# A change to a kernel

A Trainium2 kernel in raw Bass. Each change is traced through the code before it is run; then its result is given, and at the end why.

## The inputs

From the reference program:

~~~python
D_MODEL = 1024
BATCH = 1
SEQ = 256
DEPTH = 2
DEC_BATCH = 8
DEC_SEQ = 4
PAST_LEN = 1024
PAGE_SIZE = 128
HG_HEADS = 4
HG_DIM = 128
HG_WIDTH = HG_HEADS * HG_DIM
SSM_HEADS = 8
SSM_HEAD_DIM = 64
SSM_WIDTH = SSM_HEADS * SSM_HEAD_DIM
SSM_GROUPS = 2
SSM_STATE = 128
SSM_CONV = 4
SSM_CONV_DIM = SSM_WIDTH + 2 * SSM_GROUPS * SSM_STATE
ATT_WINDOWS = (128, 512, 2048)
ATT_DILATIONS = (1, 4, 16)
ATT_N_GROUPS = 3
ATT_HEADS = 4
ATT_HEAD_DIM = 64
ATT_WIDTH = ATT_HEADS * ATT_HEAD_DIM
ATT_KEYS = 128
ATT_BLOCK = 128
ATT_SCALE = ATT_HEAD_DIM ** -0.5
SCAN_CHUNK = 64
OFF_HG = 0
OFF_SSM = OFF_HG + 4 * HG_WIDTH
OFF_ATT = OFF_SSM + SSM_WIDTH + SSM_CONV_DIM + SSM_HEADS
OFF_GATE = OFF_ATT + ATT_N_GROUPS * 3 * ATT_WIDTH
N_IN = OFF_GATE + 3 * D_MODEL
D_FF = 11 * D_MODEL // 4
N_EXPERTS = 8
TOP_K = 2
D_FF_EXPERT = 7 * D_MODEL // 2
N_DENSE = (DEPTH + 1) // 2
N_MOE = DEPTH // 2
EPS = 1e-6
kernel_name = 'hybrid_hgrn2_ssd_dilated_decoder_step'
~~~

The reference program's inputs, by name, type and shape:

~~~text
x_prompt: float32 [1, 256, 1024]
x_sample: float32 [8, 4, 1024]
state_hgrn: float32 [2, 8, 4, 128, 128]
state_ssm: float32 [2, 8, 8, 64, 128]
state_conv: float32 [2, 8, 3, 1024]
cache_kv_w128: float32 [2, 8, 128, 2, 4, 64]
cache_kv_w512: float32 [2, 8, 512, 2, 4, 64]
cache_kv_w2048: float32 [2, 8, 1024, 2, 4, 64]
w_in: float32 [2, 1024, 8968]
mix_norm: float32 [2, 1024]
hgrn_lb_logits: float32 [2, 512]
hgrn_norm: float32 [2, 128]
ssm_conv_w: float32 [2, 4, 1024]
ssm_conv_b: float32 [2, 1024]
ssm_dt_bias: float32 [2, 8]
ssm_a_log: float32 [2, 8]
ssm_d: float32 [2, 8]
ssm_norm: float32 [2, 512]
att_q_norm: float32 [2, 3, 64]
att_k_norm: float32 [2, 3, 64]
w_out_hgrn: float32 [2, 512, 1024]
w_out_ssm: float32 [2, 512, 1024]
w_out_att: float32 [2, 256, 1024]
w_o: float32 [2, 1024, 1024]
ffn_norm: float32 [2, 1024]
w_ffn_up: float32 [1, 1024, 5632]
w_ffn_down: float32 [1, 2816, 1024]
w_router: float32 [1, 1024, 8]
w_moe_up: float32 [1, 8, 1024, 7168]
w_moe_down: float32 [1, 8, 3584, 1024]
~~~

## The kernel

This version passes the check below. Parts that the changes do not touch are left out, as marked.

~~~python
from contextlib import ExitStack
import concourse.bass as bass
from concourse import mybir
F32 = mybir.dt.float32
I32 = mybir.dt.int32
U32 = mybir.dt.uint32
ALU = mybir.AluOpType
ACT = mybir.ActivationFunctionType
AX = mybir.AxisListType
P = 128
D = 1024
KT = D // P
TP, DB, DS = 256, 8, 4
TS = DB * DS
T = TP + TS
DEPTH = 2
# ... lines 17 to 20 left out
NEXP = 8
# ... lines 22 to 32 left out
BLK = [(0, 128), (128, 128), (256, 32)]
# ... lines 34 to 41 left out
CAP = 96
TT = CAP // 32
FA, FB = 512, 384
V_MIX, V_FFN, V_CW, V_CB, V_SN, V_HN, V_LB, V_QN, V_KN, V_N = 0, 8, 16, 48, 56, 60, 61, 65, 68, 71
# ... lines 46 to 52 left out
NS_MIX = NS_HG + NS_SSM + NS_AG + NS_OUT + NS_WO
NS_DUP, NS_DDN = NDT, 2 * KT
# ... lines 55 to 61 stand in the diff
    vexp_ready=4, s0_scaled=4, hg_osq=1, hg_rstd=1, hg_done=1,
    conv_done=1, conv_exp=1, xs_ready=1, conv_tail=1, z_exp=1, z_gated=1,
    dt_neg=1, dt_log=1, dt_cum=1, dt_exp=1, dt_ready=1,
    w_exp=8, w_ready=8, bexp_ready=2, h0_scaled=4, ep_ready=4,
    ssm_y=1, ssm_ysq=1, ssm_rstd=1, ssm_done=1,
# ... lines 67 to 72 stand in the diff
                   w_out_att, w_o, ffn_norm, w_ffn_up, w_ffn_down, w_router, w_moe_up, w_moe_down,
                   y_prompt, y_sample, p_hgrn, p_ssm, p_conv, p_kv128, p_kv512, p_kv2048,
                   s_hgrn, s_ssm, s_conv, s_kv128, s_kv512, s_kv2048):
    ctx = ExitStack()
    with ctx:
        def sb(name, shape, dt=F32):
            return ctx.enter_context(nc.sbuf_tensor(name, shape, dt))
        def sem(name):
            return ctx.enter_context(nc.semaphore(name))
        mem = sb("mem", [P, 18816 + 16384 + RING * SLAB])
        arena = mem[:, 0:18816]
# ... lines 84 to 86 left out
        xT = sb("xT", [P, KT, T])
        hflat = sb("hflat", [P, KT * T])
        hT = hflat[:, :].rearrange("p (k t) -> p k t", k=KT)
        MOE0 = 11136
        eslot = [mem[:, MOE0 + i * ESLAB:MOE0 + (i + 1) * ESLAB] for i in range(MRING)]
        def view(base, at, *shape):
            n = 1
            for s in shape:
                n *= s
            v = base[:, at:at + n]
            if len(shape) == 2:
                v = v.rearrange("p (a b) -> p a b", a=shape[0])
            elif len(shape) == 3:
                v = v.rearrange("p (a b c) -> p a b c", a=shape[0], b=shape[1])
            return v
# ... lines 102 to 160 left out
        pTn = view(arena, 9216 + 9 * P, AG, P)
        om = [view(arena, 9216 + 12 * P + 512 * i, 2, 256) for i in range(2)]
# ... lines 163 to 188 stand in the diff
        rstd = arena[:, 10836:10836 + T]
        assert 10836 + T <= MOE0
        sc = [view(arena, 16128, 1, 384), view(arena, 16512, 2, 384)]
        PT = [view(arena, 17280, 1, 384), view(arena, 17664, 2, 384)]
        ident = sb("ident", [P, P])
        ones = sb("ones", [P, P])
        pairs = sb("pairs", [P, P])
        lmask = sb("lmask", [P, 7, P])
        causal = sb("causal", [P, P])
# ... lines 198 to 206 left out
        iota = sb("iota", [P, P])
        dts = sb("dts", [SH, 5, T])
        vecs = sb("vecs", [P, DEPTH, V_N])
# ... lines 210 to 212 left out
        dskip = sb("dskip", [P, DEPTH, 4])
        ep = sb("ep", [P, 4, TS])
        col = sb("col", [P, 40])
# ... lines 216 to 225 stand in the diff
        bank_filled = [sem(f"bank_filled{i}") for i in range(8)]
        bank_drained = [sem(f"bank_drained{i}") for i in range(8)]
        slab_in = [sem(f"slab_in{i}") for i in range(RING)]
        st_out = sem("st_out")
        ident_ready, consts_ready, vecs_in, x_in = map(sem, ("ident_ready", "consts_ready", "vecs_in", "x_in"))
        lb_ready, wdt_in, cstate_in, stored = map(sem, ("lb_ready", "wdt_in", "cstate_in", "stored"))
        s0_in = [sem(f"s0_in{i}") for i in range(2)]
        h0_in = [sem(f"h0_in{i}") for i in range(2)]
        conv_out = [0] * DEPTH
        v_used, up_exp, a_ready, lb_exp = map(
            sem, ("v_used", "up_exp", "a_ready", "lb_exp"))
        stores = [0]
        k_in = [sem(f"k_in{i}") for i in range(5)]
        k_used, om_used = sem("k_used"), sem("om_used")
        act_order, dve_order, pool_order = sem("act_order"), sem("dve_order"), sem("pool_order")
        jobs, fills = {}, [0] * 8
        def job(key, b):
            assert key not in jobs, key
            jobs[key] = (b, fills[b])
            fills[b] += 1
# ... lines 246 to 255 left out
        def plan_mixer(L):
# ... lines 257 to 347 left out
            job(("oT", L), 4)
            for k in range(4):
                job(("oP", L, k), k)
            for m in range(KT):
# ... lines 352 to 357 stand in the diff
                for t in range(2):
                    acc_job(("up", L, s, t))
# ... lines 360 to 364 left out
        for L in range(DEPTH):
            job(("vecs", L), 4)
        for L in range(DEPTH):
            job(("dskip", L), 4)
        for L in range(DEPTH):
# ... lines 370 to 382 stand in the diff
        def filled(key):
            b, n = jobs[key]
            return bank_filled[b], n + 1
        def drained(key):
            b, n = jobs[key]
            return bank_drained[b], n + 1
        def psum(key):
            return bank[jobs[key][0]]
        KEY_BUFFER = [0, 1, 2, 0, 1, 2, 0, 1]
        VALUE_BUFFER = [2, 0, 1, 3, 4, 2, 0, 1]
        def cache_buffer(which, b):
            return (VALUE_BUFFER if which else KEY_BUFFER)[b]
        def cache_in(L, which, b):
            order = KEY_BUFFER + VALUE_BUFFER
# ... lines 397 to 405 left out
        slabs = []
# ... lines 407 to 433 left out
        for L in range(DEPTH):
# ... lines 435 to 440 left out
        def load_rounds(eng):
# ... lines 442 to 455 stand in the diff
            loop_raised[name] += 1
            return loop_signals[name], 1
        def expert(r, e):
            return r * NEXP + e
        def advance(eng, *names):
            for name in names:
                eng.sem_inc(loop_signals[name], LOOP[name])
# ... lines 463 to 470 left out
        slab_here = [sem(f"slab_here{i}") for i in range(MRING)]
# ... lines 472 to 483 left out
        def _(sp):
            issued = [0]
            def weights_until(n_end):
                for n in range(issued[0], n_end):
                    if n >= RING:
                        sp.wait_ge(*filled(last_use[n - RING]))
                    for c0, src in slabs[n]:
                        k, w = src.shape[1], src.shape[2]
                        sp.dma_start(slot[n % RING][:, c0:c0 + k * w].rearrange("p (k n) -> p k n", k=k),
                                     src).then_inc(slab_in[n % RING], 16)
                issued[0] = max(issued[0], n_end)
# ... lines 495 to 514 left out
            for L in range(DEPTH):
                vr = arena[:, 3 * D + P * L:3 * D + P * L + P]
                rows = [(V_MIX, mix_norm[L].rearrange("(a p) -> a p", p=P)),
# ... lines 518 to 530 left out
            for L in range(DEPTH):
# ... lines 532 to 610 left out
                for g, dst in enumerate((s_kv128, s_kv512, s_kv2048)):
                    store(dst[L].rearrange("b i two h d -> (b i) (two h d)"), kvtok[0:TS, 2, g, :])
# ... lines 613 to 621 stand in the diff
            with sp.Fori(0, nr) as r:
                for e in range(NEXP):
                    it = expert(r, e)
                    for n, (kind, k0, nk) in enumerate(eslabs):
# ... lines 626 to 642 left out
            sp.wait_ge(st_out, 16 * 2 * DEPTH)
            for i in range(2):
                sp.wait_ge(s0_in[i], 16 * 4 * DEPTH)
                sp.wait_ge(h0_in[i], 16 * 4 * DEPTH)
        @block.gpsimd
        def _(pool):
            count = [0]
            def step(ins):
                count[0] += 1
                ins.then_inc(pool_order, 1)
                pool.wait_ge(pool_order, count[0])
            def say(ins, name, L, k=1):
                ins.then_inc(*up(name))
                pool.wait_ge(*at(name, L, k))
# ... lines 657 to 755 left out
        def _(pe):
# ... lines 757 to 759 left out
            new_h = [None]
            def open_bank(key):
                b, n = jobs[key]
                assert opened[b] == n, key
                opened[b] += 1
                if n > 0:
                    pe.wait_ge(bank_drained[b], n)
                return bank[b]
            def close_bank(ins, key):
                ins.then_inc(bank_filled[jobs[key][0]], 1)
            def put(out, lhsT, rhs, start=True, stop=True):
                return mm(out, lhsT, rhs, start=start, stop=stop, skip_group_check=True)
            def turn(out, in_):
                k, m = in_.shape
                if m == P:
                    return nc.tensor.transpose(out, in_, ident[0:k, 0:k])
                return put(out, in_, ident[0:k, 0:k])
# ... lines 777 to 780 left out
            def contract(key, w, c0, nk, src, width=P):
                acc = open_bank(key)
# ... lines 783 to 790 stand in the diff
                for _ in products:
                    pass
            def proj_tile(L, t):
# ... lines 794 to 797 left out
                acc = open_bank(key)
# ... lines 799 to 805 stand in the diff
                        close_bank(ins, key)
                        n_slab[0] += t % 2
                    yield
            def proj_slab(L, keys, nk, src):
                w = take_slab(nk, P * len(keys))
                for i, key in enumerate(keys):
                    close_bank(contract(key, w, P * i, nk, src), key)
                n_slab[0] += 1
            def mean_over_features(L, which):
# ... lines 815 to 821 stand in the diff
                t0, n = BLK[blk]
                acc = open_bank(key)
                for i, m in enumerate(tiles):
                    ins = turn(acc[0:n, P * i:P * i + P], src[:, m, t0:t0 + n])
                    if i == len(tiles) - 1:
                        close_bank(ins, key)
                    yield
# ... lines 829 to 1131 left out
            def sample_scores(L, pair):
# ... lines 1133 to 1140 left out
                for g in (1, 2, 0):
                    for x in range(4):
                        kt_, p, rows = KTr[(2 * pair + x // 2) % 3], x % 2, slice(32 * x, 32 * x + 32)
# ... lines 1144 to 1182 left out
            def sample_new_values(L):
                oT = open_bank(("oT", L))
# ... lines 1185 to 1212 left out
            def sample_heads(L, pair):
                oT = psum(("oT", L))
# ... lines 1215 to 1223 left out
            def mixer(L):
# ... lines 1225 to 1273 left out
                pe.wait_ge(*drained(("oT", L)))
                n_slab[0] += 4
                proj_slab(L, [("out", L, 2, m) for m in range(KT)], 2, yall[:, 8:10, :])
                for s in range(NS_WO):
                    w = take_slab(KT, 256)
                    for i in range(2):
                        key = ("wo", L, 2 * s + i)
                        acc = open_bank(key)
                        for k in range(KT):
                            if s == 0 and i == 0:
# ... lines 1284 to 1293 stand in the diff
                        key = ("up", L, s, t)
                        close_bank(contract(key, w[:, KT * t:KT * t + KT, :], 0, KT, hT), key)
                    n_slab[0] += 1
                h = NDT // 2
                for m in range(KT):
                    acc = open_bank(("down", L, m))
                    for half in range(2):
                        w = take_slab(h, P)
                        for k in range(h):
                            if m == 0:
                                pe.wait_ge(*drained(("up", L, half * h + k, 1)))
# ... lines 1305 to 1317 left out
            pe.wait_ge(vecs_in, 16 * 14 * DEPTH)
# ... lines 1319 to 1329 left out
            for L in range(DEPTH):
                mixer(L)
                if L == 0:
# ... lines 1333 to 1369 stand in the diff
                        m = 4 * half + i
                        for b in range(3):
                            ins = put(bank[gate_bank[half]][:, CAP * i:CAP * i + CAP], htok[:, b, P * m:P * m + P],
                                      Pm[:, b, :], b == 0, b == 2)
                    ins.then_inc(*lup("m_gathered"))
            scatter_bank = up_bank + y_bank[0:1]
            def scatter(it, j):
                if j == 0:
                    pe.wait_ge(*lat("m_weights", it, TT))
                    pe.wait_ge(*lat("m_hid", it, 2 * TT))
                    pe.wait_ge(*lat("m_y", it, 2))
                for b in range(TT):
                    for q in range(4):
                        if j == 1 and b == 0:
                            pe.wait_ge(*lat("m_added", it, q + 1))
# ... lines 1385 to 1387 left out
                        if b == TT - 1:
                            ins.then_inc(*lup("m_scattered"))
            with pe.Fori(0, nr) as r:
                gather(expert(r, 0))
                for e in range(NEXP):
# ... lines 1393 to 1405 left out
                    def slab_down(n):
# ... lines 1407 to 1420 left out
                        ins.then_inc(*lup("m_slab"))
                    def turn_hidden(part):
                        ex, n, at0 = (exA, 4, 0) if part == "A" else (exB, 3, 4)
                        for i in range(n):
                            if i == 0:
                                pe.wait_ge(*lat("m_hid", it, TT * (1 if part == "A" else 2)))
# ... lines 1427 to 1429 left out
                            ins.then_inc(*lup("m_hidden"))
                    pe.wait_ge(*lat("m_hg", it, 2))
                    for n in range(4):
                        slab_product(n, gate_bank)
# ... lines 1434 to 1439 stand in the diff
                                    ins = turn(bank[up_bank[b]][:, t0:t0 + nt], Pc[0:nt, tb, b, :])
                            ins.then_inc(*lup("m_turned"))
                    pe.wait_ge(*lat("m_weights", it, TT))
                    for n in range(4, 8):
                        slab_product(n, up_bank)
                    pe.wait_ge(*lat("m_gated", it, TT))
                    for n in range(8, 11):
                        slab_product(n, gate_bank)
                        if n == 8:
                            pe.wait_ge(*lat("m_added", it - 1, 8))
                            turn_hidden("A")
                    pe.wait_ge(*lat("m_hidT", it, 3))
                    for n in range(11, 14):
                        slab_product(n, up_bank)
                    pe.wait_ge(*lat("m_hidT", it, 4))
                    for n in range(14, 21):
# ... lines 1456 to 1460 left out
                        if n == 17:
                            pe.wait_ge(*lat("m_hidT", it, 7))
# ... lines 1463 to 1465 left out
            pe.wait_ge(*lat("m_added", expert(nr - 1, NEXP - 1), 8))
# ... lines 1467 to 1470 left out
        def _(act):
            count = [0]
            def step(ins):
                count[0] += 1
                ins.then_inc(act_order, 1)
                act.wait_ge(act_order, count[0])
# ... lines 1477 to 1482 stand in the diff
            def fn(out, in_, f, **kw):
                return nc.scalar.activation(out, in_, f, **kw)
            def copy_out(out, key, src):
                act.wait_ge(*filled(key))
                empty(fn(out, src, ACT.Copy), key)
# ... lines 1488 to 1490 left out
            def features_mean(L, which):
                for half in range(2):
                    if L > 0 and which == 0:
                        act.wait_ge(*drained(("down", L - 1, 4 * half + 3)))
# ... lines 1495 to 1505 stand in the diff
                say(fn(dist[:, :, 0:w], dist[:, :, 0:w], ACT.Exp), "lvl_decay", L, i + 1)
# ... lines 1507 to 1713 left out
            def dense(L):
                features_mean(L, 1)
                for s in range(NS_DUP):
# ... lines 1717 to 1721 left out
                    fn(e, psum(key)[:, 0:T], ACT.Tanh, scale=0.5).then_inc(up_exp, 1)
# ... lines 1723 to 1745 left out
            for L in range(DEPTH):
# ... lines 1747 to 1763 stand in the diff
                for half in range(2):
                    act.wait_ge(*lat("m_gathered", it, half + 1))
                    fn(hg[:, 4 * half:4 * half + 4, :], bank[half][:, 0:4 * CAP].rearrange("p (a b) -> p a b", a=4),
                       ACT.Copy).then_inc(*lup("m_hg"))
            with act.Fori(0, nr) as r:
                gathered_out(expert(r, 0))
                for e in range(NEXP):
                    it = expert(r, e)
                    def gate_exp(part):
                        ex, f, n = (exA, FA, done_after["gA"]) if part == "A" else (exB, FB, done_after["gB"])
                        act.wait_ge(*lat("m_slab", it, n))
                        for b in range(TT):
                            fn(ex[:, b, :], bank[b][:, 0:f], ACT.Tanh, scale=0.5).then_inc(*lup("m_exp"))
                    def hidden_out(part):
                        n, at0 = (4, 0) if part == "A" else (3, 4)
                        for i in range(n):
                            act.wait_ge(*lat("m_hidden", it, at0 + i + 1))
                            fn(hidT[:, at0 + i, :, :].rearrange("p b c -> p (b c)"), bank[3 + i][:, 0:TT * P], ACT.Copy
                               ).then_inc(*lup("m_hidT"))
                    act.wait_ge(*lat("m_turned", it, 1))
                    for b in range(TT):
                        fn(Cm[:, b, :], bank[3 + b][:, 0:T], ACT.Copy).then_inc(*lup("m_weights"))
# ... lines 1786 to 1801 left out
        def _(dve):
            count = [0]
            ve = nc.vector
            def step(ins):
                count[0] += 1
                ins.then_inc(dve_order, 1)
                dve.wait_ge(dve_order, count[0])
            def say(ins, name, L, k=1):
                ins.then_inc(*up(name))
                dve.wait_ge(*at(name, L, k))
            def empty(ins, key):
                ins.then_inc(bank_drained[jobs[key][0]], 1)
                dve.wait_ge(*drained(key))
            def tt(out, a, b, op):
                return ve.tensor_tensor(out, a, b, op)
            def sigmoid_times(out, tanh, b):
                return ve.scalar_tensor_tensor(out, tanh, 1.0, b, ALU.add, ALU.mult)
            def halved(out, a, b, op):
                return ve.scalar_tensor_tensor(out, a, 0.5, b, ALU.mult, op)
# ... lines 1821 to 1832 stand in the diff
                dve.wait_ge(*at("hg_exp", L, 2))
# ... lines 1834 to 2122 left out
            def mixer(L):
# ... lines 2124 to 2173 left out
                for m in range(4, KT):
                    gated(1, m)
# ... lines 2176 to 2181 stand in the diff
                    say(tt(gates[:, m, :], gates[:, m, :], gates[:, 16 + m, :], ALU.add), "mixed_ready", L, m + 1)
                for m in range(KT):
# ... lines 2184 to 2189 stand in the diff
                    e = ffe[s % 4]
                    dve.wait_ge(up_exp, s + 1)
                    key = ("up", L, s, 0)
# ... lines 2193 to 2248 left out
            for L in range(DEPTH):
                dve.wait_ge(*drained(("vecs", L)))
# ... lines 2251 to 2264 left out
            step(tt(lb[:, 1, 0, :], s4, lbe[:, 0, :], ALU.subtract))
            step(ve.tensor_scalar(lb[:, :, 1, :], lb[:, :, 0, :], -1.0, 1.0, ALU.mult, ALU.add))
            for L in range(DEPTH):
# ... lines 2268 to 2324 stand in the diff
                    for q in range(4):
                        m = 2 * q + j
                        dve.wait_ge(*lat("m_scattered", it, 4 * j + q + 1))
                        tt(xT[:, m, :], xT[:, m, :], bank[3 + q][:, 0:T], ALU.add).then_inc(*lup("m_added"))
            with dve.Fori(0, nr) as r:
                order = [0]
# ... lines 2331 to 2343 stand in the diff
                                               .to_broadcast([n, TT, 4, 32]), comb[0:n, b, e:e + 1], None, ALU.mult)
                        if b < 2:
                            lstep(ins)
                    ins.then_inc(*lup("m_sel"))
                select(expert(r, 0), 0)
                for e in range(NEXP):
                    it = expert(r, e)
                    def gate(part):
                        ex, f, k0 = (exA, FA, 0) if part == "A" else (exB, FB, TT)
                        for b in range(TT):
                            x = ex[:, b, :]
                            dve.wait_ge(*lat("m_exp", it, k0 + b + 1))
                            sigmoid_times(x, x, bank[b][:, 0:f]).then_inc(*lup("m_gated"))
                    def hidden(part):
                        ex, f, k0 = (exA, FA, 0) if part == "A" else (exB, FB, TT)
                        dve.wait_ge(*lat("m_gated", it, k0 + TT))
                        dve.wait_ge(*lat("m_slab", it, done_after["u" + part]))
                        for b in range(TT):
                            halved(ex[:, b, :], ex[:, b, :], bank[3 + b][:, 0:f], ALU.mult).then_inc(*lup("m_hid"))
# ... lines 2363 to 2365 left out
                    if e < NEXP - 1:
                        select(it + 1, e + 1)
# ... lines 2368 to 2381 stand in the diff
        'ssm_dt_bias', 'ssm_a_log', 'ssm_d', 'ssm_norm', 'att_q_norm', 'att_k_norm', 'w_out_hgrn', 'w_out_ssm',
        'w_out_att', 'w_o', 'ffn_norm', 'w_ffn_up', 'w_ffn_down', 'w_router', 'w_moe_up', 'w_moe_down']
# ... lines 2384 to 2403 left out
~~~

## The check

Each version is built for the chip and then run in the instruction-level simulator with its race detector on. The run must end, and the outputs must be finite and agree with the reference within bounds. A version can fail by a data race, a semaphore race, a deadlock, NaN or inf, wrong values, a read of memory that it has not written, or a refusal by the build. The simulator fills memory that was never written with NaN and refuses most reads of bytes that still belong to an earlier tile.

## Change 1, to the kernel above

~~~diff
--- before.py
+++ after.py
@@ -55,7 +55,7 @@
 NS_DENSE = NS_DUP + NS_DDN
 SIG_MAX = 2.0 ** 62
 PER = dict(
-    x_squared=4, rstd_ready=2, h_ready=16,
+    x_squared=2, rstd_ready=1, h_ready=8,
     hg_exp=3, hg_plus=1, hg_sig=1, hg_clamped=1, hg_log=1, hg_gated=1, hg_zeroed=1,
     lvl_dist=8, lvl_decay=8, lvl_q=8, lvl_k=8,
     kd_dist=1, kd_decay=1, kd_ready=1, hg_tail=1, qe_ready=1,
@@ -67,6 +67,7 @@
     qk_sq=3, qk_rstd=3, qk_ready=3, sc_neg=8, sc_exp=8, sc_ready=8,
     qx_ready=1, ss_neg=1, ss_exp=1, ss_ready=1, two_summed=8, mixed_ready=8,
 )
+FFN_PER = dict(f_squared=2, f_rstd=1, f_ready=8)
 def hybrid_decoder(nc, x_prompt, x_sample, state_hgrn, state_ssm, state_conv, cache_kv_w128, cache_kv_w512,
                    cache_kv_w2048, w_in, mix_norm, hgrn_lb_logits, hgrn_norm, ssm_conv_w, ssm_conv_b,
                    ssm_dt_bias, ssm_a_log, ssm_d, ssm_norm, att_q_norm, att_k_norm, w_out_hgrn, w_out_ssm,
@@ -163,26 +164,28 @@
         assert 14592 + AG * 4 * P == 16128 and NKEY + AG * P <= 1400
         qsq = yall[:, 4:8, :]
         yrows = view(arena, 0, 3, D)
-        htok = view(arena, 0, 3, D)
-        Pm = view(arena, 3072, 3, CAP)
-        Pc = view(arena, 3360, 3, TT, P)
-        Cm = view(arena, 4512, TT, T)
-        hg = view(arena, 5376, KT, CAP)
-        exB = view(arena, 6144, TT, FB)
-        hidT = view(arena, 7296, 7, TT, P)
+        htok = view(arena, 6912, 3, D)
+        xsq = view(arena, 4608, KT, T)
+        hidT = view(arena, 0, 7, TT, P)
+        hg = view(arena, 2688, KT, CAP)
+        Pm = view(arena, 3456, 3, CAP)
+        Pc = view(arena, 3744, 3, TT, P)
+        Cm = view(arena, 4896, TT, T)
+        exB = view(arena, 5760, TT, FB)
         exA = view(hflat, 0, TT, FA)
         yb = view(hflat, TT * FA, TT, 256)
         lg = view(arena, 9984, 3, NEXP)
         top = view(arena, 10008, 3, NEXP)
         topi = view(arena, 10032, 3, NEXP).bitcast(U32)
         topf = view(arena, 10056, 3, NEXP)
-        pick = view(arena, 10080, 2, NEXP)
         chosen = view(arena, 10096, 3, NEXP)
         comb = view(arena, 10120, 3, NEXP)
         rank = view(arena, 10148, 3, NEXP)
-        rw = view(arena, 10176, 3, 4)
-        chosenT = arena[0:NEXP, 10188:10188 + T]
-        placeT = arena[0:NEXP, 10476:10476 + T]
+        rw = view(arena, 10176, 4, 3)
+        t_ln, t_rstd, t_root = (arena[:, 10192 + 4 * i:10195 + 4 * i] for i in range(3))
+        pick = view(arena, 10208, 3, 2, NEXP)
+        spread = view(arena, 10256, 3, NEXP)
+        route = arena[:, 9984:10280]
         rcount = arena[0:1, 10764:10768]
         wr = view(arena, 10768, KT, NEXP)
         rounds = arena[0:1, 10832:10833].bitcast(I32)
@@ -216,10 +219,17 @@
         eps = sb("eps", [P, 1])
         lbe = sb("lbe", [P, DEPTH, 4])
         bank = [ctx.enter_context(nc.psum_tensor(f"bank{i}", [P, 512], F32)) for i in range(8)]
-        signals = {name: sem(name) for name in PER}
-        raised = dict.fromkeys(PER, 0)
+        signals = {name: sem(name) for name in PER | FFN_PER}
+        raised = dict.fromkeys(PER | FFN_PER, 0)
         def at(name, L, k=1):
             return signals[name], L * PER[name] + k
+        def at_norm(name, L, which, k=1):
+            if which == 0:
+                return at(name, L, k)
+            return signals[FFN_NAME[name]], k
+        def norm_signal(name, which):
+            return FFN_NAME[name] if which else name
+        FFN_NAME = dict(x_squared="f_squared", rstd_ready="f_rstd", h_ready="f_ready")
         def up(name):
             raised[name] += 1
             return signals[name], 1
@@ -352,6 +362,11 @@
                 acc_job(("out", L, 2, m))
             for m in range(KT):
                 acc_job(("wo", L, m))
+                if L == DEPTH - 1 and m % 4 == 0:
+                    for b in range(3):
+                        job(("htok", b, m // 4), b)
+                if L == DEPTH - 1 and m == 0:
+                    job(("logits", 0), 3)
         def plan_dense(L):
             job(("norm", L, 1), 0)
             for s in range(NS_DUP):
@@ -370,13 +385,7 @@
             plan_mixer(L)
             if L == 0:
                 plan_dense(L)
-        job(("norm", 1, 1), 0)
-        for k in range(6):
-            job(("htok", k // 2, k % 2), 1 + k % 4)
-        job(("logits", 0), 5)
-        job(("choice", 0), 6)
-        job(("place", 0), 7)
-        job(("count", 0), 5)
+        job(("rank", 0), 4)
         for b in range(3):
             job(("y", b, 0), 2 * b % 4)
             job(("y", b, 1), 2 * b % 4 + 1)
@@ -442,14 +451,15 @@
             eng.wait_ge(rounds_ready, 1)
             return eng.value_load(rounds, min_val=1, max_val=-(-T // CAP))
         block = ctx.enter_context(nc.Block())
-        LOOP = dict(m_sel=1, m_gathered=2, m_hg=2, m_turned=1, m_weights=TT, m_scattered=8, m_added=8,
+        LOOP = dict(m_pick=1, m_sel=1, m_gathered=2, m_hg=2, m_turned=1, m_weights=TT, m_scattered=8, m_added=8,
                     m_slab=21, m_exp=2 * TT, m_gated=2 * TT, m_hid=2 * TT, m_hidden=7, m_hidT=7, m_y=2)
         loop_signals = {name: sem(name) for name in LOOP}
         loop_raised = dict.fromkeys(LOOP, 0)
-        htok_zeroed, w_router_in, rounds_ready, rank_moved, dve_loop, chosen_exp, chosen_exped, chosen_ready, places_ready = map(
-            sem, ("htok_zeroed", "w_router_in", "rounds_ready", "rank_moved", "dve_loop", "chosen_exp", "chosen_exped",
-                  "chosen_ready", "places_ready"))
-        NDVE = 5
+        (htok_zeroed, w_router_in, rounds_ready, rank_moved, dve_loop, top_exp, chosen_ready, router_x,
+         router_sq, token_rstd) = map(
+            sem, ("htok_zeroed", "w_router_in", "rounds_ready", "rank_moved", "dve_loop", "top_exp",
+                  "chosen_ready", "router_x", "router_sq", "token_rstd"))
+        NDVE = 4 * NEXP + 7
         def lat(name, it, k):
             return loop_signals[name], (it + 1) * LOOP[name] + k
         def lup(name):
@@ -613,9 +623,10 @@
                 for b in range(5, DB):
                     sp.wait_ge(*values_used(L, b - 5))
                     load_cache(L, 1, b)
+            weights_until(len(slabs) - 1)
+            sp.wait_ge(*filled(("oT", DEPTH - 1)))
+            sp.dma_start(wr, w_router[0].rearrange("(k p) e -> p k e", p=P)).then_inc(w_router_in, 16)
             weights_until(len(slabs))
-            sp.wait_ge(*filled(("wo", 1, KT - 1)))
-            sp.dma_start(wr, w_router[0].rearrange("(k p) e -> p k e", p=P)).then_inc(w_router_in, 16)
             up_v = w_moe_up[0].rearrange("e (k p) n -> p e k n", p=P)
             down_v = w_moe_down[0].rearrange("e (k p) n -> p e k n", p=P)
             nr = load_rounds(sp)
@@ -783,8 +794,8 @@
                 wait_for_h, new_h[0] = new_h[0], None
                 for k in range(nk):
                     if wait_for_h:
-                        L, before = wait_for_h
-                        pe.wait_ge(*at("h_ready", L, before + k + 1))
+                        L, which = wait_for_h
+                        pe.wait_ge(*at_norm("h_ready", L, which, k + 1))
                     ins = put(acc[0:width, 0:T], w[:, k, c0:c0 + width], src[:, k, :], k == 0, k == nk - 1)
                 return ins
             def run(products):
@@ -799,7 +810,7 @@
                 wait_for_h, new_h[0] = new_h[0], None
                 for k in range(KT):
                     if wait_for_h:
-                        pe.wait_ge(*at("h_ready", L, wait_for_h[1] + k + 1))
+                        pe.wait_ge(*at_norm("h_ready", L, wait_for_h[1], k + 1))
                     c0 = P * (t % 2)
                     ins = put(acc[:, 0:T], w[:, k, c0:c0 + P], hT[:, k, :], k == 0, k == KT - 1)
                     if k == KT - 1:
@@ -815,7 +826,7 @@
                 acc = open_bank(("norm", L, which))
                 for k in range(KT):
                     if k % 4 == 0:
-                        pe.wait_ge(*at("x_squared", L, 2 * which + k // 4 + 1))
+                        pe.wait_ge(*at_norm("x_squared", L, which, k // 4 + 1))
                     ins = put(acc[:, 0:T], ones[:, :], hT[:, k, :], k == 0, k == KT - 1)
                 close_bank(ins, ("norm", L, which))
             def token_rows(key, src, blk, tiles):
@@ -1284,10 +1295,34 @@
                                 pe.wait_ge(*at("mixed_ready", L, k + 1))
                             ins = put(acc[:, 0:T], w[:, k, P * i:P * i + P], gates[:, k, :], k == 0, k == KT - 1)
                         close_bank(ins, key)
+                        m = 2 * s + i
+                        if L == DEPTH - 1 and m > 0:
+                            router_tile(m - 1)
                     n_slab[0] += 1
+                if L == DEPTH - 1:
+                    router_tile(KT - 1)
+            def router_tile(m):
+                if m == 0:
+                    pe.wait_ge(w_router_in, 16)
+                    open_bank(("logits", 0))
+                acc = psum(("logits", 0))
+                pe.wait_ge(router_x, m + 1)
+                for b, (t0, n) in enumerate(BLK):
+                    ins = put(acc[0:n, 8 * b:8 * b + 8], hT[:, m, t0:t0 + n], wr[:, m, :], m == 0 and b == 0, False)
+                pe.wait_ge(router_sq, m + 1)
+                for b, (t0, n) in enumerate(BLK):
+                    ins = put(acc[0:n, 24 + b:25 + b], xsq[:, m, t0:t0 + n], ones[:, 0:1], False, m == KT - 1 and b == 2)
+                if m == KT - 1:
+                    close_bank(ins, ("logits", 0))
+                for b, (t0, n) in enumerate(BLK):
+                    key = ("htok", b, m // 4)
+                    rows = open_bank(key) if m % 4 == 0 else psum(key)
+                    ins = turn(rows[0:n, P * (m % 4):P * (m % 4) + P], hT[:, m, t0:t0 + n])
+                    if m % 4 == 3:
+                        close_bank(ins, key)
             def dense(L):
                 mean_over_features(L, 1)
-                new_h[0] = (L, KT)
+                new_h[0] = (L, 1)
                 for s in range(NS_DUP):
                     w = take_slab(2 * KT, P)
                     for t in range(2):
@@ -1333,37 +1368,25 @@
                     dense(L)
             pe.wait_ge(*drained(("wo", 1, KT - 1)))
             advance(pe, "m_slab")
-            mean_over_features(1, 1)
-            pe.wait_ge(*at("h_ready", 1, 2 * KT))
-            for k in range(6):
-                run(token_rows(("htok", k // 2, k % 2), hT, k // 2, range(4 * (k % 2), 4 * (k % 2) + 4)))
-            pe.wait_ge(w_router_in, 16)
-            acc = open_bank(("logits", 0))
-            for b, (t0, n) in enumerate(BLK):
-                for k in range(KT):
-                    ins = put(acc[0:n, 8 * b:8 * b + 8], hT[:, k, t0:t0 + n], wr[:, k, :], k == 0, k == KT - 1)
-            close_bank(ins, ("logits", 0))
-            acc = open_bank(("choice", 0))
+            acc = open_bank(("rank", 0))
             pe.wait_ge(chosen_ready, 1)
             for b, (t0, n) in enumerate(BLK):
-                ins = put(acc[0:NEXP, t0:t0 + n], chosen[0:n, b, :], ident[0:n, 0:n])
-            close_bank(ins, ("choice", 0))
-            acc = open_bank(("place", 0))
-            pe.wait_ge(places_ready, 1)
+                for c in range(b + 1):
+                    rows = P if c < b else n
+                    to = ones[0:P, 0:n] if c < b else causal[0:n, 0:n]
+                    put(acc[0:n, 8 * b:8 * b + 8], to, chosen[0:rows, c, :], b == 0, False)
             for b, (t0, n) in enumerate(BLK):
-                ins = put(acc[0:n, 8 * b:8 * b + 8], placeT[:, t0:t0 + n], ident[0:NEXP, 0:NEXP])
-            close_bank(ins, ("place", 0))
-            acc = open_bank(("count", 0))
-            close_bank(put(acc[0:1, 0:NEXP], chosenT[:, T - 1:T], ident[0:NEXP, 0:NEXP]), ("count", 0))
+                ins = put(acc[0:1, 32:32 + NEXP], ones[0:n, 0:1], chosen[0:n, b, :], False, b == 2)
+            close_bank(ins, ("rank", 0))
             for k in range(6):
                 pe.wait_ge(*drained(("htok", k // 2, k % 2)))
-            pe.wait_ge(*drained(("place", 0)))
-            pe.wait_ge(*drained(("count", 0)))
+            pe.wait_ge(*drained(("logits", 0)))
+            pe.wait_ge(*drained(("rank", 0)))
             advance(pe, "m_gathered", "m_turned", "m_hidden", "m_scattered")
             gate_bank, up_bank, y_bank = (0, 1, 2), (3, 4, 5), (6, 7)
             nr = load_rounds(pe)
             def gather(it):
-                pe.wait_ge(*lat("m_sel", it, 1))
+                pe.wait_ge(*lat("m_pick", it, 1))
                 pe.wait_ge(*lat("m_gated", it, 0))
                 for half in range(2):
                     for i in range(4):
@@ -1434,6 +1457,7 @@
                         if n < 2 and e > 0:
                             scatter(it - 1, n)
                         if n == 2:
+                            pe.wait_ge(*lat("m_sel", it, 1))
                             for b in range(TT):
                                 pe.wait_ge(*lat("m_added", it - 1, 5 + b))
                                 for tb, (t0, nt) in enumerate(BLK):
@@ -1477,6 +1501,9 @@
             def say(ins, name, L, k=1):
                 ins.then_inc(*up(name))
                 act.wait_ge(*at(name, L, k))
+            def say_norm(ins, name, L, which, k=1):
+                ins.then_inc(*up(norm_signal(name, which)))
+                act.wait_ge(*at_norm(name, L, which, k))
             def empty(ins, key):
                 ins.then_inc(bank_drained[jobs[key][0]], 1)
                 act.wait_ge(*drained(key))
@@ -1495,11 +1522,11 @@
                     if which == 1:
                         act.wait_ge(*drained(("wo", L, 4 * half + 3)))
                     m = slice(4 * half, 4 * half + 4)
-                    say(fn(hT[:, m, :], xT[:, m, :], ACT.Square), "x_squared", L, 2 * which + half + 1)
+                    say_norm(fn(hT[:, m, :], xT[:, m, :], ACT.Square), "x_squared", L, which, half + 1)
                 key = ("norm", L, which)
                 act.wait_ge(*filled(key))
                 empty(fn(rstd, psum(key)[:, 0:T], ACT.Ln, scale=1.0 / D, bias=eps[:, :]), key)
-                say(fn(rstd, rstd, ACT.Exp, scale=-0.5), "rstd_ready", L, which + 1)
+                say_norm(fn(rstd, rstd, ACT.Exp, scale=-0.5), "rstd_ready", L, which)
             def level_decay(L, i):
                 act.wait_ge(*at("lvl_dist", L, i + 1))
                 w = T if LEVELS[i] <= 16 else TP
@@ -1747,17 +1774,32 @@
                 mixer(L)
                 if L == 0:
                     dense(L)
-            features_mean(1, 1)
             act.wait_ge(htok_zeroed, 1)
-            for k in range(6):
-                b, half = k // 2, k % 2
-                n = BLK[b][1]
-                copy_out(htok[0:n, b, 512 * half:512 * half + 512], ("htok", b, half), psum(("htok", b, half))[0:n, :])
-            for b, (t0, n) in enumerate(BLK):
-                act.wait_ge(chosen_exp, b + 1)
-                ins = fn(rw[0:n, b, 0:1], rw[0:n, b, 0:1], ACT.Exp)
-                ins.then_inc(chosen_exped, 1)
-                act.wait_ge(chosen_exped, b + 1)
+            def token_copies(half):
+                for b, (t0, n) in enumerate(BLK):
+                    key = ("htok", b, half)
+                    copy_out(htok[0:n, b, 512 * half:512 * half + 512], key, psum(key)[0:n, :])
+            for m in range(KT):
+                act.wait_ge(*drained(("wo", 1, m)))
+                ins = fn(xsq[:, m, :], xT[:, m, :], ACT.Square)
+                ins.then_inc(router_sq, 1)
+                act.wait_ge(router_sq, m + 1)
+                if m == 5:
+                    token_copies(0)
+            step(fn(t_ln[:, 0:1], eps[:, :], ACT.Ln))
+            key = ("logits", 0)
+            act.wait_ge(*filled(key))
+            step(fn(t_ln[:, 0:2], psum(key)[:, 24:26], ACT.Ln, scale=1.0 / D, bias=eps[:, :]))
+            step(fn(t_ln[0:TS, 2:3], psum(key)[0:TS, 26:27], ACT.Ln, scale=1.0 / D, bias=eps[0:TS, :]))
+            step(fn(t_root, t_ln, ACT.Exp, scale=0.5))
+            ins = fn(t_rstd, t_ln, ACT.Exp, scale=-0.5)
+            ins.then_inc(token_rstd, 1)
+            act.wait_ge(token_rstd, 1)
+            token_copies(1)
+            act.wait_ge(*drained(("logits", 0)))
+            ins = fn(rw[:, 0, :], rw[:, 0, :], ACT.Exp)
+            ins.then_inc(top_exp, 1)
+            act.wait_ge(top_exp, 1)
             advance(act, "m_hg", "m_exp", "m_hidT", "m_y")
             nr = load_rounds(act)
             def gathered_out(it):
@@ -1821,12 +1863,13 @@
             def plus(v, name, L, k=1):
                 say(ve.tensor_scalar(v, v, 1.0, SIG_MAX, ALU.add, ALU.min), name, L, k)
             def normalise(L, which):
-                dve.wait_ge(*at("rstd_ready", L, which + 1))
+                dve.wait_ge(*at_norm("rstd_ready", L, which))
                 v = V_MIX if which == 0 else V_FFN
                 for m in range(KT):
                     ins = ve.scalar_tensor_tensor(hT[:, m, :], xT[:, m, :], vecs[:, L, v + m:v + m + 1], rstd,
                                                   ALU.mult, ALU.mult)
-                    say(ins, "h_ready", L, KT * which + m + 1)
+                    ins.then_inc(*up(norm_signal("h_ready", which)))
+                    dve.wait_ge(*at_norm("h_ready", L, which, m + 1))
             def hgrn_inputs(L):
                 dve.wait_ge(*at("hg_exp", L, 1))
                 step(sigmoid_times(hgp[:, 0:4, :], qt, hgp[:, 0:4, :]))
@@ -2176,6 +2219,10 @@
                 for pair in range(4):
                     sample_heads(L, pair)
                 sample_output(L)
+                if L == DEPTH - 1:
+                    step(ve.memset(route, 0.0))
+                    ve.memset(htok[:, 2, :], 0.0).then_inc(htok_zeroed, 1)
+                    dve.wait_ge(htok_zeroed, 1)
                 for m in range(KT):
                     gated(2, m)
                     dve.wait_ge(*at("two_summed", L, m + 1))
@@ -2184,6 +2231,11 @@
                     key = ("wo", L, m)
                     dve.wait_ge(*filled(key))
                     empty(halved(xT[:, m, :], psum(key)[:, 0:T], xT[:, m, :], ALU.add), key)
+                    if L == DEPTH - 1:
+                        g = V_FFN + m
+                        ins = ve.tensor_scalar(hT[:, m, :], xT[:, m, :], vecs[:, L, g:g + 1], None, ALU.mult)
+                        ins.then_inc(router_x, 1)
+                        dve.wait_ge(router_x, m + 1)
             def dense(L):
                 normalise(L, 1)
                 for s in range(NS_DUP):
@@ -2268,57 +2320,35 @@
                 mixer(L)
                 if L == 0:
                     dense(L)
-            ve.memset(htok[:, 2, :], 0.0).then_inc(htok_zeroed, 1)
-            normalise(1, 1)
             key = ("logits", 0)
             dve.wait_ge(*filled(key))
             step(ve.tensor_copy(lg[:, 0:2, :].rearrange("p b e -> p (b e)"), psum(key)[:, 0:16]))
-            empty(ve.tensor_copy(lg[0:TS, 2, :], psum(key)[0:TS, 16:24]), key)
+            step(ve.tensor_copy(lg[0:TS, 2, :], psum(key)[0:TS, 16:24]))
             for b, (t0, n) in enumerate(BLK):
                 step(ve.max(top[0:n, b, :], lg[0:n, b, :]))
                 step(ve.max_index(topi[0:n, b, :], top[0:n, b, :], lg[0:n, b, :]))
-                step(ve.tensor_copy(topf[0:n, b, :], topi[0:n, b, :]))
-                ins = tt(rw[0:n, b, 0:1], top[0:n, b, 1:2], top[0:n, b, 0:1], ALU.subtract)
-                ins.then_inc(chosen_exp, 1)
-                dve.wait_ge(chosen_exp, b + 1)
-                dve.wait_ge(chosen_exped, b + 1)
-                e1, den, p1, p2 = (rw[0:n, b, i:i + 1] for i in range(4))
-                step(ve.tensor_scalar(den, e1, 1.0, None, ALU.add))
-                step(ve.reciprocal(p1, den))
-                step(tt(p2, p1, e1, ALU.mult))
-                for i in range(2):
-                    step(ve.tensor_scalar(pick[0:n, i, :], iota[0:n, 0:NEXP], topf[0:n, b, i:i + 1], None, ALU.is_equal))
-                step(tt(chosen[0:n, b, :], pick[0:n, 0, :], pick[0:n, 1, :], ALU.add))
-                step(ve.tensor_scalar(comb[0:n, b, 0:NEXP], pick[0:n, 0, :], p1, None, ALU.mult))
-                ins = ve.scalar_tensor_tensor(comb[0:n, b, 0:NEXP], pick[0:n, 1, :], p2, comb[0:n, b, 0:NEXP], ALU.mult, ALU.add)
-                if b < 2:
-                    step(ins)
-                else:
-                    ins.then_inc(chosen_ready, 1)
-                    dve.wait_ge(chosen_ready, 1)
-            key = ("choice", 0)
+            step(ve.tensor_copy(topf.rearrange("p b e -> p (b e)"), topi.rearrange("p b e -> p (b e)")))
+            step(tt(pick, iota[:, 0:NEXP].unsqueeze(1).unsqueeze(1).to_broadcast([P, 3, 2, NEXP]),
+                    topf[:, :, 0:2].unsqueeze(3).to_broadcast([P, 3, 2, NEXP]), ALU.is_equal))
+            ins = tt(chosen, pick[:, :, 0, :], pick[:, :, 1, :], ALU.add)
+            ins.then_inc(chosen_ready, 1)
+            dve.wait_ge(chosen_ready, 1)
+            e1, den, p1, p2 = (rw[:, i, :] for i in range(4))
+            step(tt(e1, top[:, :, 1], top[:, :, 0], ALU.subtract))
+            dve.wait_ge(token_rstd, 1)
+            empty(tt(e1, e1, t_rstd, ALU.mult), ("logits", 0))
+            step(ve.memset(Pm[:, 2, :], 0.0))
+            key = ("rank", 0)
             dve.wait_ge(*filled(key))
-            empty(ve.tensor_copy(placeT, psum(key)[0:NEXP, 0:T]), key)
-            step(ve.tensor_tensor_scan(chosenT, placeT, placeT, 0.0, ALU.add, ALU.max))
-            step(tt(placeT, placeT, chosenT, ALU.mult))
-            ins = ve.tensor_scalar(placeT, placeT, -1.0, None, ALU.add)
-            ins.then_inc(places_ready, 1)
-            dve.wait_ge(places_ready, 1)
-            key = ("place", 0)
-            dve.wait_ge(*filled(key))
-            step(ve.tensor_copy(rank[:, 0:2, 0:NEXP], psum(key)[:, 0:16].rearrange("p (b e) -> p b e", b=2)))
-            empty(ve.tensor_copy(rank[0:TS, 2, 0:NEXP], psum(key)[0:TS, 16:24]), key)
-            key = ("count", 0)
-            dve.wait_ge(*filled(key))
-            empty(ve.tensor_reduce(rcount[:, 0:1], psum(key)[0:1, 0:NEXP], AX.X, ALU.max), key)
+            step(tt(rank[:, 0:2, :], psum(key)[:, 0:16].rearrange("p (b e) -> p b e", b=2), chosen[:, 0:2, :], ALU.mult))
+            step(tt(rank[0:TS, 2, :], psum(key)[0:TS, 16:24], chosen[0:TS, 2, :], ALU.mult))
+            empty(ve.tensor_reduce(rcount[:, 0:1], psum(key)[0:1, 32:32 + NEXP], AX.X, ALU.max), key)
             step(ve.tensor_scalar(rcount[:, 1:2], rcount[:, 0:1], float(CAP), 1.0, ALU.is_gt, ALU.add))
-            step(ve.tensor_scalar(rcount[:, 2:3], rcount[:, 0:1], 2.0 * CAP, None, ALU.is_gt))
-            step(tt(rcount[:, 3:4], rcount[:, 1:2], rcount[:, 2:3], ALU.add))
-            ins = ve.tensor_copy(rounds, rcount[:, 3:4])
+            step(ve.scalar_tensor_tensor(rcount[:, 2:3], rcount[:, 0:1], 2.0 * CAP, rcount[:, 1:2], ALU.is_gt, ALU.add))
+            ins = ve.tensor_copy(rounds, rcount[:, 2:3])
             ins.then_inc(rounds_ready, 1)
             dve.wait_ge(rounds_ready, 1)
-            advance(dve, "m_sel", "m_weights", "m_gated", "m_hid", "m_added")
-            step(ve.memset(Pm[:, 2, :], 0.0))
+            advance(dve, "m_pick", "m_sel", "m_weights", "m_gated", "m_hid", "m_added")
             nr = load_rounds(dve)
             def add_scattered(it):
                 for j in range(2):
@@ -2331,13 +2361,28 @@
                 def lstep(ins):
                     order[0] += 1
                     ins.then_inc(dve_loop, 1)
-                    dve.wait_ge(dve_loop, r * (NEXP * NDVE) + order[0])
+                    dve.wait_ge(dve_loop, r * NDVE + order[0])
+                def weights():
+                    dve.wait_ge(top_exp, 1)
+                    lstep(ve.tensor_scalar(den, e1, 1.0, None, ALU.add))
+                    lstep(ve.reciprocal(den, den))
+                    lstep(tt(p1, den, t_root, ALU.mult))
+                    lstep(tt(p2, p1, e1, ALU.mult))
+                    lstep(tt(comb, pick[:, :, 0, :], p1.unsqueeze(2).to_broadcast([P, 3, NEXP]), ALU.mult))
+                    lstep(tt(spread, pick[:, :, 1, :], p2.unsqueeze(2).to_broadcast([P, 3, NEXP]), ALU.mult))
+                    lstep(tt(comb, comb, spread, ALU.add))
                 def select(it, e):
                     dve.wait_ge(*lat("m_gathered", it - 1, 2))
                     dve.wait_ge(*lat("m_turned", it - 1, 1))
                     for b, (t0, n) in enumerate(BLK):
-                        lstep(ve.tensor_scalar(Pm[0:n, b, :], iota[0:n, 0:CAP], rank[0:n, b, e:e + 1], None,
-                                               ALU.is_equal))
+                        ins = ve.tensor_scalar(Pm[0:n, b, :], iota[0:n, 1:CAP + 1], rank[0:n, b, e:e + 1],
+                                               t_rstd[0:n, b:b + 1], ALU.is_equal, ALU.mult)
+                        if b < 2:
+                            lstep(ins)
+                    ins.then_inc(*lup("m_pick"))
+                    dve.wait_ge(*lat("m_pick", it, 1))
+                    if e == 0:
+                        weights()
                     for b, (t0, n) in enumerate(BLK):
                         ins = ve.tensor_scalar(Pc[0:n, b, :, :].rearrange("p b (q t) -> p b q t", q=4),
                                                Pm[0:n, b, :].rearrange("p (b t) -> p b t", b=TT).unsqueeze(2)
@@ -2368,14 +2413,14 @@
                     hidden("A")
                     gate("B")
                     hidden("B")
-                assert order[0] == NEXP * NDVE, order
+                assert order[0] == NDVE, order
                 add_scattered(expert(r, NEXP - 1))
                 dve.wait_ge(*lat("m_sel", expert(r, NEXP - 1), 1))
                 for b, (t0, n) in enumerate(BLK):
                     ve.tensor_scalar(rank[0:n, b, :], rank[0:n, b, :], float(-CAP), None, ALU.add
                                      ).then_inc(rank_moved, 1)
                 dve.wait_ge(rank_moved, r * 3 + 3)
-        assert raised == {k: DEPTH * v for k, v in PER.items()}, {k: v for k, v in raised.items() if v != DEPTH * PER[k]}
+        assert raised == {k: DEPTH * v for k, v in PER.items()} | FFN_PER, raised
         assert loop_raised == {k: NEXP * v for k, v in LOOP.items()}, loop_raised
 _INS = ['x_prompt', 'x_sample', 'state_hgrn', 'state_ssm', 'state_conv', 'cache_kv_w128', 'cache_kv_w512',
         'cache_kv_w2048', 'w_in', 'mix_norm', 'hgrn_lb_logits', 'hgrn_norm', 'ssm_conv_w', 'ssm_conv_b',
~~~

### Trace

1. The hunks, in order.
   - PER halves `x_squared`, `rstd_ready` and `h_ready`. FFN_PER adds three signals for the one dense norm.
   - The arena views move: `htok` 6912, `hidT` 0, `hg` 2688, `Pm` 3456, `Pc` 3744, `Cm` 4896, `exB` 5760. New views are `xsq` at 4608, `t_ln`, `t_rstd`, `t_root`, `spread` and `route`, and `pick` moves to 10208.
   - `at_norm` and `norm_signal` appear. The plan puts `htok` in banks 0-2, `logits` in bank 3 and `rank` in bank 4.
   - LOOP gains `m_pick`, and NDVE becomes 39.
   - SP loads `wr` after `oT`. PE gains `router_tile` and a rank product, and waits `m_pick` and `m_sel` separately.
   - ACT squares into `xsq`, copies tokens, and forms Ln and Exp. DVE writes `hT` during `wo`, batches the router, and splits `select`.

2. Norm counters. Layer 0 raises `x_squared` 2 times and layer 1 another 2, so the total is 4 = DEPTH*2. `h_ready` reaches 16 = 2*8. `f_squared`, `f_rstd` and `f_ready` rise 2, 1 and 8 times in `dense(0)`. `at_norm("h_ready", 0, 1, 8)` waits for `f_ready` 8. The final assert compares exactly these numbers, so it holds.

3. Views in floats.
   - `hidT` is 0..2688, `hg` ..3456, `Pm` ..3744, `Pc` ..4896, `Cm` ..5760, `exB` ..6912 and `htok` ..9984.
   - `xsq` is 4608..6912. It shares bytes with `Pc`, `Cm` and `exB`, but those are written only after `logits` is filled, which follows PE's last read of `xsq`.
   - The router block is `rw` 10176..10188, `t_ln` 10192, `t_rstd` 10196, `t_root` 10200, `pick` 10208..10256 and `spread` ..10280. `route` covers all of it.
   - `yall`, `gates` and other older views are in left-out lines, so what preceded `htok` there is not decidable.

4. Does the early `wr` load lock up? SP runs `weights_until(len(slabs) - 1)`, waits for `filled(("oT", 1))`, loads `wr`, then issues the last slab. PE first needs `wr` in `router_tile(0)`, after `wo` 0 and 1 are closed. Even a ring of two would need only `wo` 1 filled for the next-to-last slab. No cycle appears.

5. Does the second half of `htok` lock up? `router_tile(4)` runs after `wo` 5 closes and needs banks 0-2 drained. ACT drains them in `token_copies(0)`, after square 5, which needs DVE to drain `wo` 5. The first half closed in `router_tile(3)`, before `wo` 5. ACT can go on, then PE. At the end, `router_tile(7)` closes the second half with no further drain owed by ACT.

6. Accumulation in bank 3. The only `start` is m=0, b=0, with 128 output partitions, so every quadrant's bits are cleared. Columns 8-26 then overwrite on first touch and add for m=1..7. The rank bank does the same: b=0 starts, b=1 adds `ones` over block 0 and `causal` over its own, and columns 32-39 begin clear. The Trainium skill's PSUM page describes this as the permitted idiom for disjoint columns. The filling of `causal` is left out; its orientation is undecided.

7. Arithmetic. `hT` holds x*g, and logits without rstd keep their order because rstd is positive. `e1` is multiplied by `t_rstd` before Exp. `Pm` carries rstd, while `p1` carries `t_root`, so `Pc` carries the plain weight. Ranks are 1-based, zero when not chosen, and compared with iota 1..96. After subtracting 96, ranks 97..192 match in round 1. Counts above 96 and 192 give 2 and 3 rounds.

8. Unwritten rows. Block 2 has 32 rows, yet `pick`, `chosen`, `e1` and `comb` run over 128. DVE zeroes `route` and waits, then signals `htok_zeroed`; ACT waits for that before writing `t_ln`. Rows 32..127 of column 2 are therefore 0, and Exp gives 1. `Pm[:, 2, :]` and `htok[:, 2, :]` are zeroed before use.

9. Loop counts. Each `select` makes 2 + 2 `lstep` calls, so eight give 32, and `weights()` adds 7: 39 = NDVE. At r=1 the wait base is 39. `m_pick` rises 8 times per round, and DVE's advance supplies the first 1. The last `Pm` write signals `m_pick`, and DVE waits for it before forming `Pc`. PE reads `Pc` only after `m_sel` at n=2. `Pm` is rewritten only after `m_gathered` of the previous expert.

10. Who reads bank 3 after `close_bank(ins, ("logits", 0))`? DVE does `dve.wait_ge(*filled(key))` and then `ve.tensor_copy(lg[:, 0:2, :]..., psum(key)[:, 0:16])`. ACT does `act.wait_ge(*filled(key))` and then `fn(t_ln[:, 0:2], psum(key)[:, 24:26], ACT.Ln, ...)`. Both waits are met by the same increment of `bank_filled[3]`.

11. Is anything between them? `token_rstd` orders DVE's later multiply after ACT, and the drain comes after that multiply. Neither comes before DVE's two copies. ACT's preceding `step` on `eps` does not involve DVE. Both engines can therefore read bank 3, partitions 0-127, at once, and their second reads share quadrant 0. The columns are disjoint and no write is involved. The Trainium skill's PSUM page counts reads against reads on one bank and quadrant as a collision, with disjoint columns making no difference. Whether the detector flags a pure read pair is not printed.

12. Other places. Each new DVE `tensor_tensor` has at most one PSUM input. The pointer scalars `rank` and `t_rstd` are both fp32. The `pick` operands use three free dimensions. ACT's `rw` Exp waits for the logits drain, and DVE waits for `top_exp`. Expert slabs wait for `rounds_ready`, which follows every `wo` drain.

13. Weighing. Counters, waits, zeroing and algebra close. The one access pair that nothing orders is ACT's Ln against DVE's copy on bank 3, both released by one increment. The forecast is a PSUM bank conflict there, with real doubt because both are reads. Second is the earlier occupancy of `htok`'s and `route`'s bytes, which the printed lines do not decide.

Verdict before the run: it fails with a data race (chance of passing: 46 in 100).

### Result

The version failed with a data race.

~~~text
PsumBankConflict: PSUM bank conflict (core 0): Activation READ(bank3) and the earlier DVE READ(bank3) both use PSUM bank 3, partitions 0-31, and nothing orders them: the earlier instruction is DVE instruction #854 and engine Activation is only synchronized with DVE instructions through #853.
Prior Instruction I-18271 : DVE TensorCopy wait:S[bank_filled3]>=64 out=[dt.float32@mem_set+9984:[[43392, 128], [1, 16]]] in=[dt.float32@bank3_set:[[512, 128], [1, 16]]]  update:S[dve_order]++1
Current Instruction I-15418 : ACT Activation wait:S[bank_filled3]>=64 out=[dt.float32@mem_set+10192:[[43392, 128], [1, 2]]] in=[dt.float32@bank3_set+24:[[512, 128], [1, 2]], dt.float32@eps_set:[[1, 128], [1, 1]], 0.0009765625, 0] func=ActivationFunctionType.Ln  update:S[act_order]++1
  Fil
~~~

## Trying a fix

Steps 10 and 11 found it. The message's DVE instruction #854 is the 16-column TensorCopy out of bank 3, and Activation, synchronized only through #853, is the Ln over columns 24-25. Both wait for `bank_filled3` at 64. The repair must order both Ln reads before both copies, which `token_rstd` already signals.

~~~diff
--- before.py
+++ after.py
@@ -2323,4 +2323,5 @@
             key = ("logits", 0)
             dve.wait_ge(*filled(key))
+            dve.wait_ge(token_rstd, 1)
             step(ve.tensor_copy(lg[:, 0:2, :].rearrange("p b e -> p (b e)"), psum(key)[:, 0:16]))
             step(ve.tensor_copy(lg[0:TS, 2, :], psum(key)[0:TS, 16:24]))
@@ -2336,5 +2337,4 @@
             e1, den, p1, p2 = (rw[:, i, :] for i in range(4))
             step(tt(e1, top[:, :, 1], top[:, :, 0], ALU.subtract))
-            dve.wait_ge(token_rstd, 1)
             empty(tt(e1, e1, t_rstd, ALU.mult), ("logits", 0))
             step(ve.memset(Pm[:, 2, :], 0.0))
~~~

ACT waits for each Ln through `step` before the Exp that raises `token_rstd`, so both DVE copies now follow both Ln reads. The moved wait still precedes the multiply by `t_rstd`. ACT needs only `filled` of `logits` and earlier DVE work to reach that Exp, so no cycle forms, and no count changes. The remaining risk is a later fault that the stop hid: the orientation of `causal`, or bytes used by left-out lines. Chance of passing: 84 in 100.

The patched version passed the check.

The pass confirms that ordering both Ln reads before both copies is enough, and that no later fault was hidden from the check; the patched version was not run on a chip. It cures the fault with slightly more order than needed: the copies, `ve.max` and the picks now also wait for the two `ACT.Exp` on `t_ln`, and lose that overlap. A bank of their own for the sums of squares, opened and closed in `router_tile`, would keep it if one is free there; the printed lines of the plan do not show that. The forecast's "must" is too strict: both copies before both Ln reads, with ACT waiting for DVE's second copy, would order the bank as well. The forecast's "ACT needs only `filled` of `logits` and earlier DVE work" leaves out `filled` of the first `htok` half, which PE closes before `logits`.

## Why change 1 failed

The rule is in the Trainium skill's page on PSUM: ScalarE and VectorE may not use one bank and quadrant at once, reads against reads included, and disjoint columns do not help. Before the change DVE alone read the logits bank, and ACT read none of it. On a chip the outputs could be harmed: the page reports `PSUM_COLLISION` and wrong data for such reads. Whether these short reads would overlap was not run.

The trace in hindsight. The forecast of a failure was right. Steps 10 and 11 decided it. Step 11 left open whether the checker flags two reads; the message settles that it does. Step 3 left the earlier occupants of `htok` to unprinted lines, and step 6 the orientation of `causal`. The patched version changes neither the placement nor the rank product, so its pass settles both for the simulator and the check's inputs, the placement being step 13's second doubt. The ring argument in step 4 also leans on unprinted slab lines; the pass shows no deadlock.

To carry over. When a change packs a second result into a PSUM bank that another engine already reads, check that the two engines' reads of that bank are ordered wherever they share a 32-partition quadrant, not merely both placed after the fill; disjoint columns do not separate them, different quadrants do.
